# A change to a kernel

A Trainium2 kernel in raw Bass. Each change is traced through the code before it is run; then its result is given, and at the end why.

## The inputs

From the reference program:

~~~python
D_MODEL = 1024
BATCH = 1
SEQ = 1024
DEPTH = 2
N_EVEN = (DEPTH + 1) // 2
N_ODD = DEPTH // 2
DN_ALPHA = (2.0 * DEPTH) ** 0.25
DN_BETA = (8.0 * DEPTH) ** -0.25
RNN_WIDTH = D_MODEL // 2
RNN_HEADS = 8
RNN_HEAD_DIM = RNN_WIDTH // RNN_HEADS
CONV_WIDTH = 4
RG_C = 8.0
MLA_HEADS = 8
MLA_NOPE = 64
MLA_ROPE = 32
MLA_V = 64
MLA_Q_RANK = D_MODEL // 4
MLA_KV_RANK = D_MODEL // 8
MLA_WIDTH = MLA_HEADS * MLA_V
ROPE_THETA = 10000.0
Q_BLOCK = 128
AB_WIDTH = RNN_WIDTH + MLA_WIDTH
AB_IN = RNN_WIDTH + AB_WIDTH + MLA_Q_RANK + MLA_KV_RANK + MLA_ROPE
SSD_INNER = 2 * D_MODEL
SSD_HEAD_DIM = 64
SSD_HEADS = SSD_INNER // SSD_HEAD_DIM
SSD_GROUPS = 4
SSD_STATE = 128
SSD_CHUNK = 128
SSD_CONV_DIM = SSD_INNER + 2 * SSD_GROUPS * SSD_STATE
SSD_IN = SSD_INNER + SSD_CONV_DIM + SSD_HEADS
DEPTH_2 = 1
MIX_WIDTH = D_MODEL
ATTN_WIDTH = MIX_WIDTH // 2
SSM_WIDTH = MIX_WIDTH - ATTN_WIDTH
HEAD_DIM = 64
N_HEADS = ATTN_WIDTH // HEAD_DIM
BLOCK = 128
SSM_GROUP = 16
D_FF = 2816
def setup_inputs(seed=0):
    out = dict(first_inputs(seed))
    for name, value in second_inputs(seed + 1).items():
        if name != "x":
            out[name + "_2"] = value
    return out
def setup_inputs(seed=0):
    import zlib
    import numpy as np
    out = dict(_drawn_inputs(seed))
    spreads = {}
    factors = {'ab_conv_b': 2.693,
     'ab_gate_a_b': 8.0,
     'ab_gate_x_b': 8.0,
     'mla_q_norm': 8.0,
     'mla_kv_norm': 8.0,
     'ssd_conv_b': 4.148,
     'a_re_2': 200.0,
     'b_glu_2': 23.167,
     'ffn2_post_g_2': 3.542,
     'a_im_2': 33.296,
     'log_dt_2': 37.944,
     'b_re_2': 45.32,
     'b_im_2': 46.936,
     'c_re_2': 45.472,
     'c_im_2': 46.256}
    for name, (base, spread) in spreads.items():
        noise = np.random.default_rng([zlib.crc32(name.encode()), seed]).standard_normal(out[name].shape)
        drawn = base * np.exp(spread * noise) if base else spread * noise
        out[name] = __import__('jax').numpy.asarray(drawn.astype(out[name].dtype))
    for name, factor in factors.items():
        out[name] = (out[name] * factor).astype(out[name].dtype)
    return out
~~~

## The kernel

This version passes the check below. Parts that the changes do not touch are left out, as marked.

~~~python
import math
from contextlib import ExitStack
import numpy as np
import concourse.bass as bass
from concourse import mybir
F32 = mybir.dt.float32
F32R = mybir.dt.float32r
I32 = mybir.dt.int32
ALU = mybir.AluOpType
ACT = mybir.ActivationFunctionType
P = 128
SEQ = 1024
# ... lines 13 to 15 left out
HALF = 512
# ... lines 17 to 22 left out
SSD_INNER, SSD_HEADS, SSD_GROUPS, SSD_P = 2048, 32, 4, 64
# ... lines 24 to 35 left out
B_IN = 0
B_OUT = B_IN + 16
B_DT = B_OUT + KT
B_SSD = B_DT + 1
SSD_BLOCKS = 18
B_FFN1 = B_SSD + SSD_GROUPS * SSD_BLOCKS
SSD_AHEAD = 3
# ... lines 43 to 52 left out
SSD_OUT = frozenset(b for (_, kind, _), b in SSD_AT.items() if kind == "out")
# ... lines 54 to 56 left out
MIX_HEAD = 6
B_MIX = B_FFN1 + FFN_BLOCKS
B_GLU = B_MIX + 16 + MIX_HEAD
B_MIXOUT = B_GLU + 4
# ... lines 61 to 64 left out
    at = 0
# ... lines 66 to 95 left out
def _build(nc, ctx, ins, out):
# ... lines 97 to 102 left out
    def at(name, kib, shape, dt=F32):
        return nc.alloc_sbuf_tensor_at(name, shape, dt, offset=base + int(kib * 1024))
    WS = at("WS", 0, [P, 2, 1024])
    WH = at("WH", 8, [P, 2, 1024], F32R)
    WL = at("WL", 16, [P, 2, 1024], F32R)
    IDENT = at("IDENT", 24, [P, P])
    ONES = at("ONES", 24.5, [P, P])
    GT = at("GT", 25, [P, P])
    LE = at("LE", 25.5, [P, P])
    CMASK = at("CMASK", 26, [P, P])
    VT = at("VT", 26.5, [P, VEC_COLS])
    SM = at("SM", 28.25, [P, 320])
    EP = at("EP", 29.65625, [P, 24])
    EDX = at("EDX", 29.75, [P, TT, SSD_HEADS])
# ... lines 117 to 144 left out
    YFIRST = at("YFIRST", 29.75, [P, HALF])
# ... lines 146 to 204 left out
    ZH = at("ZH", 160, [P, 4, SEQ], F32R)
    ZF = at("ZF", 96, [P, 4, SEQ])
    ZL = at("ZL", 112, [P, 4, SEQ], F32R)
# ... lines 208 to 211 left out
    SQPS = [None] + [at(f"SQP{u}", 156 if u == 2 else 192, [P, 2, HALF]) for u in (1, 2, 3)]
    RPS = [None] + [at(f"RP{u}", 188 if u == 2 else 196, [P, 2, HALF]) for u in (1, 2, 3)]
    SQQ = [at("SQQ0", 204, [P, HALF]), at("SQQ1", 29.75, [P, HALF])]
# ... lines 215 to 217 left out
    P1S, U3S, S1F, S2F = (at(n, 16 + 2 * k, [P, HALF]) for k, n in enumerate(("P1S", "U3S", "S1F", "S2F")))
    U2S, S3F = (at(n, 60 + 2 * k, [P, HALF]) for k, n in enumerate(("U2S", "S3F")))
    PH = at("PH", 32, [P, 7, HALF], F32R)
    PL = at("PL", 46, [P, 7, HALF], F32R)
    TQH = at("TQH", 128, [P, 16, HALF], F32R)
    TQL = at("TQL", 160, [P, 16, HALF], F32R)
    XLF = at("XLF", 96, [P, KT, SEQ])
    TQF = at("TQF", 160, [P, 16, HALF])
    GB = at("GB", 192, [P, 4, HALF])
    PS = [ctx.enter_context(nc.psum_tensor(f"PS{k}", [P, 1024], F32)) for k in range(2)]
    PA = ctx.enter_context(nc.psum_tensor("PA", [P, 1024], F32))
    PB = ctx.enter_context(nc.psum_tensor("PB", [P, 1024], F32))
    XRES = nc.dram_tensor("x_residual", [KT, P, SEQ], F32, kind="Internal").ap()
    HID_D = nc.dram_tensor("ffn_hidden", [2 * FT, P, HALF], F32, kind="Internal").ap()
# ... lines 232 to 243 left out
    def load_block(sp, b, src, cols=1024, i=None, per=0, kt=KT, view=None):
# ... lines 245 to 247 left out
        for dst, part in (view(WS[:, s]) if view else [(WS[:, s, 0:cols].rearrange("p (k c) -> p k c", k=kt), src)]):
# ... lines 249 to 264 left out
    LO_H, HI_H = slice(0, HALF), slice(HALF, SEQ)
    KR_BLOCK = B_IN + 15
    KR_DMAS = 8
    def load_count(b, i=None, per=0):
        n = 16 * (b // 2 + 1)
# ... lines 270 to 275 stand in the diff
        s, n = b % 2, times(b, i, per)
        ks = range(kt) if ks is None else ks
        if ks[0] == 0:
            pe.wait_ge(W_LO[s], n)
            if i is not None or n > 1:
                pe.wait_ge(PS_READ[s], n - 1)
        for k in ks:
            if after:
                after(k)
            terms = [(WH, hi), (WH, lo), (WL, hi)]
            for j, (w, x) in enumerate(terms):
                for c in ([half(0), half(1)] if h is None else [half(h)]):
                    last = nc.tensor.matmul(PS[s][0:width, c], w[:, s, k * width:(k + 1) * width], x[:, k, c],
                                            start=(k == 0 and j == 0), stop=(k == kt - 1 and j == 2))
        if ks[-1] == kt - 1:
            last.then_inc(BLOCK_DONE[s], 1)
    SQ, SUMMED, RSTD = (sem(n) for n in ("squares", "squares_summed", "rstd"))
    MROW = sem("mean_row_sums")
    NORM = {}
    at_sq = at_root = 0
    for name, kts in (("q", 2), ("kv", 1), ("ln1", 16), ("g0", 4), ("g1", 4), ("g2", 4), ("g3", 4), ("ln2", 16)):
        NORM[name] = (at_root, at_sq, kts)
        at_sq += kts
        at_root += 2 if kts == 16 else 1
    def norm_squares(act, name, x, wait=None, i=None, bufs=T):
        turn, sq0, kts = NORM[name]
# ... lines 302 to 308 left out
    def norm_rstd(act, steps, name, n, eps, i=None, bufs=T):
        turn, sq0, kts = NORM[name]
        act.wait_ge(SUMMED, sq0 + kts + (0 if i is None else i * kts))
        steps.link(nc.scalar.activation(bufs[0][:], PA[:], ACT.Ln, bias=EP[:, eps:eps + 1], scale=1.0 / n))
        nc.scalar.activation(bufs[1][:], bufs[0][:], ACT.Exp, scale=-0.5).then_inc(RSTD, 1)
    def norm_rows(pe, name, i=None, bufs=T):
        turn, sq0, kts = NORM[name]
        d_sq = 0 if i is None else i * kts
        for k in range(kts):
            pe.wait_ge(SQ, sq0 + k + 1 + d_sq)
            for h in range(2):
                last = nc.tensor.matmul(PA[:, h * HALF:(h + 1) * HALF], ONES[:], bufs[k % 2][:, h * HALF:(h + 1) * HALF],
# ... lines 321 to 326 left out
    def const_pool(pool, st):
# ... lines 328 to 330 left out
        st(ms(ONES[:], 1.0))
# ... lines 332 to 339 left out
        st(sel(out=GT[:], in_=ONES[:], compare_op=ALU.is_gt, fill=0.0, base=0, pattern=[[-1, P]], channel_multiplier=1))
        st(sel(out=LE[:], in_=ONES[:], compare_op=ALU.is_ge, fill=0.0, base=0, pattern=[[1, P]], channel_multiplier=-1))
# ... lines 342 to 351 left out
    def vec_loads():
# ... lines 353 to 366 left out
        for name, src in (("dtb", "ssd_dt_bias"), ("alog", "ssd_a_log"), ("ssd_d", "ssd_d")):
            yield vec(name, 0, SSD_HEADS), ins[src].broadcast_to([P, SSD_HEADS])
    def vecs_sync(eng, n0, n1):
        if n0 == 0:
            eng.dma_start(POSI[NOPE:NOPE + ROPE, :], ins["positions"].broadcast_to([ROPE, SEQ])).then_inc(VECS1, 16)
# ... lines 372 to 382 left out
    PAB = (PA, PB)
# ... lines 384 to 386 left out
    X_PS = (PA, PB, PS[0], PS[1], PA, PB, PA, PB)
# ... lines 388 to 398 left out
    def x_products(pe, j, h):
        if h == 0:
            pe.wait_ge(W_LO[j], 1)
        for k in range(KT):
            for i, (w, x) in enumerate(((WH, XH), (WH, XL), (WL, XH))):
                last = nc.tensor.matmul(PS[j][:, half(h)], w[:, j, k * P:(k + 1) * P], x[:, k, half(h)],
# ... lines 405 to 495 left out
        load_block(sp, KR_BLOCK, None, view=kr_view)
    def rope_tensor(pe):
# ... lines 498 to 501 left out
        nc.tensor.matmul(PB[:, 1:2], SM[0:1, P:2 * P], ONES[0:1, 0:1], start=True, stop=True).then_inc(ROPE_F, 1)
# ... lines 503 to 542 left out
    def in1_tensor(pe):
        for j in range(16):
# ... lines 545 to 550 left out
            if j == 9:
                pe.wait_ge(RG_SCALAR, rg_gated(1))
                norm_rows(pe, "q", bufs=LB)
            if j == 11:
                pe.wait_ge(RSTD, 1)
                norm_rows(pe, "kv", bufs=LB)
    def in1_scalar(act, st):
        for j in range(16):
            b = B_IN + j
            if 7 <= j < 15:
# ... lines 561 to 563 left out
                nc.scalar.activation(G[:, j - 7], PS[b % 2][:], ACT.Silu).then_inc(PS_READ[b % 2], 1)
            if j == 15:
# ... lines 566 to 568 left out
                nc.scalar.activation(T[2][RR], PS[b % 2][RS_], ACT.Copy).then_inc(SMALL_A, 1)
# ... lines 570 to 588 left out
    def in1_vector(dve, st):
        dve.wait_ge(VECS1, N_VECS1)
        for j in range(16):
# ... lines 592 to 596 left out
            elif j < 7:
                nc.vector.tensor_copy(Y[:, j], PS[b % 2][:]).then_inc(PS_READ[b % 2], 1)
# ... lines 599 to 620 left out
    RGP, RG_SCALAR, RG_VECTOR = (sem(n) for n in ("rg_products", "rg_by_scalar", "rg_by_vector"))
    def rg_gated(t):
        return 10 * (t // 2) + 2 * (t % 2) + 2
# ... lines 624 to 638 left out
    def rg_tensor(pe, t):
# ... lines 640 to 644 left out
        elif t == 2:
            pe.wait_ge(RSTD, 2)
        else:
            pe.wait_ge(RG_SCALAR, rg_gated(t - 1))
# ... lines 649 to 653 left out
    def rg_gates(act, t):
        if t == 2:
            act.wait_ge(RG_VECTOR, 4)
        for k, (dst, b) in enumerate(((RGR, "ga_b"), (RGI, "gx_b"))):
            act.wait_ge(RGP, 2 * t + k + 1)
            nc.scalar.activation(dst[:, t % 2], PAB[k][:], ACT.Sigmoid, bias=vec(b, t)).then_inc(RG_SCALAR, 1)
    def rg_decay(act, t):
# ... lines 661 to 663 left out
        act.wait_ge(RG_SCALAR, rg_gated(t))
        nc.scalar.activation(RGAA[:, t % 2], RGR[:, t % 2], ACT.Exp, scale=c).then_inc(RG_SCALAR, 1)
        act.wait_ge(RG_SCALAR, rg_decayed(t) - 1)
        nc.scalar.activation(RGR[:, t % 2], RGR[:, t % 2], ACT.Tanh, scale=c).then_inc(RG_SCALAR, 1)
    def rg_roots(act, t0):
        for t in (t0, t0 + 1):
            act.wait_ge(RG_VECTOR, 4 * (t // 2) + t % 2 + 1)
            nc.scalar.activation(RGR[:, t % 2], RGR[:, t % 2], ACT.Sqrt, scale=-1.0).then_inc(RG_SCALAR, 1)
    def rg_inputs(dve, st, t):
        v, j = nc.vector, t % 2
        dve.wait_ge(RG_SCALAR, rg_decayed(t))
# ... lines 675 to 677 left out
    def rg_scan(dve, st, t0):
        v = nc.vector
        for t in (t0, t0 + 1):
            dve.wait_ge(RG_SCALAR, rg_rooted(t))
            st.link(v.tensor_tensor(RGI[:, t % 2], RGI[:, t % 2], RGR[:, t % 2], ALU.mult))
            v.tensor_tensor_scan(Y[:, t], RGAA[:, t % 2], RGI[:, t % 2], 0.0, ALU.mult, ALU.add).then_inc(RG_VECTOR, 1)
    class Attention:
# ... lines 685 to 832 left out
        def read_out(self, dve, v):
# ... lines 834 to 836 left out
            src = PB[:, HALF:]
# ... lines 838 to 845 left out
        def norm_vector(self, dve, p, part):
# ... lines 847 to 854 left out
            src, d, r = self.first(p) if h == 0 else self.dst(p, 1), self.dst(p, h), PB[:, 0:HALF]
# ... lines 856 to 877 left out
    def q_norm_vector(dve, st):
# ... lines 879 to 881 left out
        dve.wait_ge(RSTD, 1)
        for k in range(2):
            nc.vector.scalar_tensor_tensor(Y[:, 4 + k], Y[:, 4 + k], vec("qn", k), LB[1][:], ALU.mult, ALU.mult).then_inc(QN, 1)
    def kv_norm_vector(dve, st):
        dve.wait_ge(RSTD, 2)
        nc.vector.scalar_tensor_tensor(Y[:, 6], Y[:, 6], vec("kvn"), LB[1][:], ALU.mult, ALU.mult).then_inc(QN, 1)
    def mla_loads(sp, st):
# ... lines 889 to 891 left out
        sp.wait_ge(PS_READ[KR_BLOCK % 2], times(KR_BLOCK))
# ... lines 893 to 911 left out
    def chunk_bank(i, c):
        return PB[:, LO_H] if i else (PS[0][:, LO_H], PS[0][:, HI_H], PS[1][:, LO_H], PS[1][:, HI_H], PB[:, LO_H], PB[:, HI_H])[c]
# ... lines 914 to 916 left out
    def project(pe, i, c):
        bank, order = chunk_bank(i, c), chunk_order(i)
# ... lines 919 to 930 left out
        if c < 4:
            pe.wait_ge(WQL[c // 2], 64 * i + 64)
            for kt in range(2):
                last = nc.tensor.matmul(bank, WUQ[:, c // 2, kt], Y[:, 4 + kt, h], start=(kt == 0), stop=(kt == 1))
        else:
            for s in range(2):
                pe.wait_ge(WQL[s], 64 * i + 64)
            last = nc.tensor.matmul(bank, WK[:].rearrange("p s c -> p (s c)"), Y[:, 6, h], start=True, stop=True)
        last.then_inc(QKP, 1)
    def project_scalar(act, i, c):
        bank, h, t = chunk_bank(i, c), half(c % 2), (i + 1) % 2
        act.wait_ge(QKP, 6 * i + chunk_order(i).index(c) + 1)
        if c < 4:
            nc.scalar.activation(QT[t][0:NOPE, c // 2, h], bank[0:NOPE], ACT.Copy)
            nc.scalar.activation(RTMP[RR, c // 2, h], bank[RS_], ACT.Copy).then_inc(QKC, 1)
        else:
            nc.scalar.activation(KTT[t][0:NOPE, 0, h], bank[0:NOPE], ACT.Copy)
            nc.scalar.activation(KTT[t][0:NOPE, 1, h], bank[NOPE:P], ACT.Copy).then_inc(QKC, 1)
    def project_vector(dve, st, i, c):
# ... lines 950 to 952 left out
        bank, h, t, s = chunk_bank(i, c), half(c % 2), (i + 1) % 2, c // 2
        dve.wait_ge(QKC, 6 * i + chunk_order(i).index(c) + 1)
        st(tt(QT[t][RR, s, h], bank[RR], COS[RR, h], ALU.mult))
# ... lines 956 to 967 left out
    def mla_beside_scalar(act, v):
        for _, i, c in mla_chunks(v):
            project_scalar(act, i, c)
    def mla_between(dve, st, v):
        if v < 4 * TT:
            for _, i, c in mla_chunks(v):
# ... lines 974 to 977 left out
    mla.before_norm = mla_before_norm
    mla.ready, mla.beside, mla.beside_scalar, mla.between = mla_ready, mla_beside, mla_beside_scalar, mla_between
    def mla_tensor(pe):
        pe.wait_ge(QN, 3)
# ... lines 982 to 987 stand in the diff
        for t in range(TT):
            if t >= 2:
                pe.wait_ge(VCOP, t - 1)
            nc.tensor.matmul(PA[:, half(t % 2)].rearrange("p (h c) -> p h c", h=MLA_HEADS), Y[:, 6, t * P:(t + 1) * P],
# ... lines 992 to 998 left out
    def mla_scalar(act):
# ... lines 1000 to 1002 left out
        for t in range(TT):
            act.wait_ge(VPROD, t + 1)
            nc.scalar.activation(VTOK[:, t], PA[:, half(t % 2)], ACT.Copy).then_inc(VCOP, 1)
        mla.scalar(act, 0, 4 * TT)
    def mla_vector(dve, st):
        v = nc.vector
        dve.wait_ge(PS_READ[KR_BLOCK % 2], times(KR_BLOCK))
# ... lines 1010 to 1042 left out
        for k in range(KT):
            act.wait_ge(GHI, k + 1)
            nc.scalar.activation(HH[:, k], T[k % 2][:], ACT.Copy).then_inc(XHI, 1)
    w_ab_out = ins["ab_w_out"][0].rearrange("(k p) c -> p k c", p=P)
    def out1_sync(sp):
# ... lines 1048 to 1053 stand in the diff
        for m in range(KT):
            b = b0 + m
            dve.wait_ge(BLOCK_DONE[b % 2], times(b))
            nc.vector.tensor_tensor(ACC[:, m], ACC[:, m], PS[b % 2][:], ALU.add).then_inc(PS_READ[b % 2], 1)
            if m == KT - 1:
# ... lines 1059 to 1074 left out
    def ln_vector(dve, st, turn, name, g, split):
# ... lines 1076 to 1081 left out
        for h in range(2):
            c = half(h)
            dve.wait_ge(RSTD, NORM[name][0] + h + 1)
# ... lines 1085 to 1092 left out
        if split:
            for k in range(KT):
                if k == 0:
                    dve.wait_ge(X_OK, 4 * KT)
# ... lines 1097 to 1102 stand in the diff
        for h in range(2):
            for k in range(KT):
                pe.wait_ge(SQ, sq0 + KT * h + k + 1)
                nc.tensor.matmul(PA[:, half(h)], ONES[:], SQB[:, k, half(h)], start=(k == 0), stop=(k == KT - 1)).then_inc(SUMMED, 1)
# ... lines 1107 to 1109 left out
    def ln_rstd(act, st, name, h):
        c = half(h)
        act.wait_ge(SUMMED, NORM[name][1] + KT * (h + 1))
        st.link(nc.scalar.activation(T[0][:, c], PA[:, c], ACT.Ln, bias=EP[:, EPS5:EPS5 + 1], scale=1.0 / D))
        nc.scalar.activation(T[1][:, c], T[0][:, c], ACT.Exp, scale=-0.5).then_inc(RSTD, 1)
# ... lines 1115 to 1140 left out
    def dt_sync(sp):
        load_block(sp, B_DT, w_ssd[:, :, SSD_INNER + SSD_CONV:], cols=KT * SSD_HEADS)
    def row_products(pe, b, k, h, width, last):
        s = b % 2
        for j, (w, x) in enumerate(((WH, XH), (WH, XL), (WL, XH))):
            i_ = nc.tensor.matmul(PS[s][0:width, half(h)], w[:, s, k * width:(k + 1) * width], x[:, k, half(h)],
                                  start=(k == 0 and j == 0), stop=(k == KT - 1 and j == 2))
        if last:
            i_.then_inc(BLOCK_DONE[s], 1)
    def dt_tensor(pe, part):
        if part == 0:
            first = SSD_AT[0, "in", 0]
# ... lines 1153 to 1158 stand in the diff
                    if k < KT:
                        pe.wait_ge(X_OK, 2 * KT + KT * h + k + 1)
                        row_products(pe, B_DT, k, h, SSD_HEADS, h == 1 and k == KT - 1)
                    if k >= late:
                        row_products(pe, first, k - late, h, P, h == 1 and k - late == KT - 1)
        elif part == 1:
            pe.wait_ge(PS_READ[B_DT % 2], times(B_DT))
            for t in range(TT):
                last = nc.tensor.transpose(PB[:, t * SSD_HEADS:(t + 1) * SSD_HEADS], DTR[0:SSD_HEADS, t * P:(t + 1) * P],
# ... lines 1168 to 1173 stand in the diff
            nc.tensor.matmul(PA[:, HALF:HALF + N_DT], GT[:], adt, start=True, stop=True)
            nc.tensor.matmul(PB[:, 0:N_DT], ONES[:], adt, start=True, stop=True)
            for a in range(2):
                last = nc.tensor.matmul(PB[:, HALF + a * P:HALF + (a + 1) * P], adt[:, a * P:(a + 1) * P], LE[:], start=True, stop=True)
            last.then_inc(DTP, 1)
    def dt_vector(dve, st, part):
# ... lines 1180 to 1182 left out
        if part == 0:
            dve.wait_ge(BLOCK_DONE[B_DT % 2], times(B_DT))
            v.tensor_copy(DTR[0:SSD_HEADS], PS[B_DT % 2][0:SSD_HEADS]).then_inc(PS_READ[B_DT % 2], 1)
            split_lo(dve, B_DT + 2, cols=cols_of(B_DT + 2))
        elif part == 1:
            dve.wait_ge(DTT_T, 1)
            st.link(v.tensor_tensor(DTT[:], PB[:, 0:N_DT].rearrange("p (t c) -> p t c", t=TT),
                                    vec("dtb", 0, 32).unsqueeze(1).broadcast_to([P, TT, SSD_HEADS]), ALU.add))
# ... lines 1191 to 1193 left out
        elif part == 2:
# ... lines 1195 to 1200 left out
            v.scalar_tensor_tensor(ADT[:], DTT[:], -1.0, vec("alog", 0, 32).unsqueeze(1).broadcast_to([P, TT, SSD_HEADS]),
                                   ALU.mult, ALU.mult).then_inc(SMALL_V, 1)
        else:
            dve.wait_ge(SMALL_A, DTD)
            st(v.tensor_tensor(EDX[:], EDX[:], DTT[:], ALU.mult))
            st.link(v.scalar_tensor_tensor(flat(NCS), PA[:, 0:N_DT], -1.0, s, ALU.mult, ALU.add))
            v.tensor_copy(EP[:, 3:4], EP[:, 0:1]).then_inc(SMALL_V, 1)
    def dt_scalar(act, part):
        if part == 0:
            split_hi(act, B_DT + 2, cols=cols_of(B_DT + 2))
# ... lines 1211 to 1215 left out
        else:
# ... lines 1217 to 1219 left out
            nc.scalar.activation(CSROW[:].rearrange("p a l -> p (a l)"), PB[:, HALF:HALF + 2 * P], ACT.Copy).then_inc(SMALL_A, 1)
            for dst, src in ((ECS, PA[:, 0:N_DT]), (EDX, PA[:, HALF:HALF + N_DT]), (CDEC, PB[:, 0:N_DT])):
# ... lines 1222 to 1226 left out
    (SSILU, STURN, SCOPY, SCB, SDEC, SMR, SYO, SYD, SST, SXDD, SSK, SPREV, SYT_OK,
     SYTURN, SGATED, SNS, SYGH, SYGL, CS_OUT) = (sem("ssd_" + n) for n in (
# ... lines 1229 to 1239 left out
    def of_group(t, g, c):
        return t[:, c, g * HPG:(g + 1) * HPG].unsqueeze(2).broadcast_to([P, HPG, SSD_P])
    heads = lambda t: t.rearrange("p (h c) -> p h c", h=HPG)
    def ssd_load(sp, g, kind, j):
        b = SSD_AT[g, kind, j]
        if kind == "out":
            src = w_ssd_out[g * GW:(g + 1) * GW, j * P:(j + 1) * P].rearrange("(k p) c -> p k c", p=P)
            load_block(sp, b, src, cols=512, kt=4)
# ... lines 1248 to 1255 left out
    def ssd_load_sums(sp, g, c):
# ... lines 1257 to 1265 left out
        src = CS_D[r:r + HPG, :].rearrange("h l -> (h l)").unsqueeze(0).broadcast_to([P, HPG * P])
        sp.dma_start(DEC[n % 2][:].rearrange("p h l -> p (h l)"), src).then_inc(CS_IN[n % 2], 16)
    def ssd_sync(sp):
        for j in range(SSD_AHEAD):
            ssd_load(sp, 0, "in", j)
        for g in range(SSD_GROUPS):
            after = ([(g + 1, "in", j) for j in range(SSD_AHEAD)] if g + 1 < SSD_GROUPS else []) + [(g, "out", m) for m in range(KT)]
# ... lines 1273 to 1280 left out
            for c in range(2, TT):
                ssd_load_sums(sp, g, c)
                if c % 2 == 0:
                    ssd_load(sp, *after[c // 2 - 1])
            for what in after[3:]:
                ssd_load(sp, *what)
    def cols_of(b):
        return 512 if b in SSD_OUT or B_GLU <= b < B_MIXOUT else 1024
    def ssd_tensor(pe):
# ... lines 1290 to 1294 left out
        for g in range(SSD_GROUPS):
# ... lines 1296 to 1309 left out
                ssd_turn_back(pe, g, f)
            if ahead:
                ssd_in(pe, g + 1, 0, range(4, KT))
            pe.wait_ge(SGATED, 4 * g + 3)
            norm_rows(pe, f"g{g}")
# ... lines 1315 to 1320 stand in the diff
    def ssd_in(pe, g, j, ks=None):
        block_products(pe, SSD_AT[g, "in", j], XH, XL, ks=ks)
    def ssd_gate_part(pe, g, n):
        block_products(pe, SSD_AT[g, "z", n // 2], XH, XL, ks=range(4 * (n % 2), 4 * (n % 2) + 4))
# ... lines 1325 to 1334 left out
    def ssd_turn_back(pe, g, f):
        if f == 0:
            pe.wait_ge(SYT_OK, TT * g + TT)
        if f >= 2:
            pe.wait_ge(SGATED, 4 * g + f - 1)
# ... lines 1340 to 1342 left out
    def ssd_scan_tensor(pe, g):
        pe.wait_ge(SCOPY, 5 * g + 5)
        pe.wait_ge(SSILU, 6 * g + 6)
        for c in range(TT):
# ... lines 1347 to 1351 left out
            if c:
                pe.wait_ge(SPREV, 7 * g + c)
                nc.tensor.matmul(PA[:, 0:GW], CT[:, tok], PREV[:], start=True, stop=True).then_inc(SYO, 1)
            if c < TT - 1:
# ... lines 1356 to 1361 stand in the diff
            for h in range(HPG):
                last = nc.tensor.matmul(PB[:, HALF + h * SSD_P:HALF + (h + 1) * SSD_P], DEC[n % 2][:, h],
                                        XTOK[:, c, h * SSD_P:(h + 1) * SSD_P], start=True, stop=True)
            last.then_inc(SYD, 1)
    def ssd_scalar(act, st):
# ... lines 1367 to 1372 left out
        for g in range(SSD_GROUPS):
# ... lines 1374 to 1383 left out
            for c in range(TT):
                if c < TT - 1:
                    ssd_decay(act, g, c + 1)
                if c % 2 == 0:
                    b = SSD_AT[g, "z", c // 2]
                    act.wait_ge(BLOCK_DONE[b % 2], times(b))
                    nc.scalar.activation(ZT[:, c // 2], PS[b % 2][:], ACT.Silu).then_inc(PS_READ[b % 2], 1)
                    split_hi(act, b + 2, cols=cols_of(b + 2))
            norm_squares(act, f"g{g}", lambda k: ZT[:, k], wait=lambda k: act.wait_ge(SGATED, 4 * g + k + 1))
# ... lines 1393 to 1425 left out
    def ssd_vector(dve, st):
# ... lines 1427 to 1434 left out
        for g in range(SSD_GROUPS):
# ... lines 1436 to 1438 left out
            for c in range(TT):
# ... lines 1440 to 1442 left out
                v.tensor_tensor(DEC[n % 2][:], DEC[n % 2][:], PB[:, 0:P].unsqueeze(1).broadcast_to([P, HPG, P]),
                                ALU.mult).then_inc(SMR, 1)
                if c:
                    ssd_add_diagonal(dve, g, c - 1)
                    dve.wait_ge(SYO, 7 * g + c)
                    st.link(v.tensor_tensor(heads(YOS[:]), heads(PA[:, 0:GW]), of_group(ECS, g, c), ALU.mult))
                if c < TT - 1:
                    dve.wait_ge(SST, 7 * g + c + 1)
                    if c == 0:
                        v.tensor_copy(PREV[:], PA[:, HALF:HALF + GW]).then_inc(SPREV, 1)
                    else:
                        dve.wait_ge(SPSC, 6 * g + c)
                        v.tensor_tensor(PREV[:], PREV[:], PA[:, HALF:HALF + GW], ALU.add).then_inc(SPREV, 1)
# ... lines 1456 to 1462 left out
            for f in range(4):
                dve.wait_ge(SYTURN, 4 * g + f + 1)
                v.tensor_tensor(ZT[:, f], ZT[:, f], PAB[f % 2][:], ALU.mult).then_inc(SGATED, 1)
            if ahead:
                ssd_conv(dve, st, g + 1, 0)
            dve.wait_ge(RSTD, NORM[f"g{g}"][0] + 1)
# ... lines 1469 to 1480 left out
            for m in range(KT):
                b = SSD_AT[g, "out", m]
                dve.wait_ge(BLOCK_DONE[b % 2], times(b))
                v.tensor_tensor(ACC[:, m], ACC[:, m], PS[b % 2][:], ALU.add).then_inc(PS_READ[b % 2], 1)
# ... lines 1485 to 1490 left out
    def ssd_add_diagonal(dve, g, c):
        dve.wait_ge(SYD, TT * g + c + 1)
        nc.vector.tensor_tensor(SYT[:, c], SYT[:, c], PB[:, HALF:HALF + GW], ALU.add).then_inc(SYT_OK, 1)
# ... lines 1494 to 1498 left out
    def ssd_pool(pool):
# ... lines 1500 to 1502 left out
        for g in range(SSD_GROUPS):
# ... lines 1504 to 1506 left out
            skip = vec("ssd_d", g * HPG, HPG).unsqueeze(2).broadcast_to([P, HPG, SSD_P])
# ... lines 1508 to 1522 left out
    P_SQ, P_SUM, P_ROWS, P_RSTD = (sem("post_" + n) for n in ("squares", "summed", "rows", "rstd"))
# ... lines 1524 to 1557 left out
    def post_rows(pe, u, h):
        pe.wait_ge(P_SUM, 14 * (u - 1) + 7 * h + 7)
        nc.tensor.matmul(PA[:, half(h)], ONES[:], RPS[u][:, h], start=True, stop=True).then_inc(P_ROWS, 1)
    def post_log(act, st, u, h):
        act.wait_ge(P_ROWS, 2 * (u - 1) + h + 1)
        st.link(nc.scalar.activation(RPS[u][:, h], PA[:, half(h)], ACT.Ln, bias=EP[:, EPS6:EPS6 + 1], scale=1.0 / D))
    def post_exp(act, u, h):
        nc.scalar.activation(RPS[u][:, h], RPS[u][:, h], ACT.Exp, scale=-0.5).then_inc(P_RSTD, 1)
# ... lines 1566 to 1568 left out
    def post_apply(dve, u, h, rows):
        if rows and rows[0] == 0:
            dve.wait_ge(P_RSTD, 2 * (u - 1) + h + 1)
# ... lines 1572 to 1604 left out
    def pre_rows(pe, u, h):
        pe.wait_ge(Q_SUM, 14 * u + 7 * h + 7)
        nc.tensor.matmul(PB[:, half(h)], ONES[:], RPRE[:, half(h)], start=True, stop=True).then_inc(Q_ROWS, 1)
# ... lines 1608 to 1622 left out
    def tail_tensor(pe, u, hi, lo, kt, ready):
        for h in range(2):
            for m in range(KT):
                block_products(pe, tail_block(u, h, m), hi, lo, kt=kt, after=ready if h == 0 and m == 0 else None, h=h)
# ... lines 1627 to 1633 left out
    def tail_vector(dve, u, add):
        v = nc.vector
        for h in range(2):
            for m in range(KT):
                b, c = tail_block(u, h, m), half(h)
                dve.wait_ge(BLOCK_DONE[b % 2], times(b))
                if add:
                    i_ = v.tensor_tensor(ACC[:, m, c], ACC[:, m, c], PS[b % 2][:, c], ALU.add)
                else:
                    i_ = v.tensor_copy(ACC[:, m, c], PS[b % 2][:, c])
# ... lines 1644 to 1673 left out
                        pre_sum(pool, u, 0, k)
        spill_pool(pool, u, 0)
    def head_tensor(pe, u, j):
        if j == 0 and u:
# ... lines 1678 to 1683 stand in the diff
            post_apply(dve, u, 1, HEAD_POST.get(j, ()))
        for k in head_low(u, j):
            pre_low(dve, u, 1, k)
    def head_scalar(act, st, u, j):
# ... lines 1688 to 1748 left out
    QUAD_OF = {A11: "B11", S2: "T2", S1: "T1", S3: "T3", A12: "B21", A22: "T4", S4: "B22"}
    BANKS = ((PS[0][:, LO_H], PS[0][:, HI_H], PS[1][:, LO_H]), (PS[1][:, HI_H], PA[:, LO_H], PA[:, HI_H]))
    BANK_OF = {A11: 0, S2: 1, S1: 2, S3: 1, A12: 0, A22: 1, S4: 2}
# ... lines 1752 to 1756 left out
    class Rows:
        def __init__(self, part, kind):
            self.part, self.kind = part, kind
        def __getitem__(self, at_):
            _, k, c = at_
            return quad(self.kind, HID_AT[PART_PAIRS[self.part][k // 2]])[:, 2 * (k % 2) + c.start // HALF]
# ... lines 1763 to 1778 left out
    def ffn_sync(sp, turn, b0, w_in, w_out):
# ... lines 1780 to 1809 left out
        for n, nf in enumerate(FFN_PARTS):
            for m in range(KT if n < 2 else 2 * KT):
# ... lines 1812 to 1814 left out
                load_block(sp, out_block(b0, n, m), src, cols=nf * P, kt=nf)
# ... lines 1816 to 1842 left out
    def quads_tensor(pe, turn, b0):
        for b in (b0 + 4 * FFN_HEAD - 2, b0 + 4 * FFN_HEAD - 1):
            pe.wait_ge(PS_READ[b % 2], times(b))
        for n in range(QUADS):
            g, banks = QUADS * turn + n, BANKS[n % 2]
            for j in range(7):
# ... lines 1849 to 1861 left out
                hi, lo, bank = quad("hi", QUAD_OF[j]), quad("lo", QUAD_OF[j]), banks[BANK_OF[j]]
                for k in range(4):
                    for t, (w, x) in enumerate(((PH, hi), (PH, lo), (PL, hi))):
                        last = nc.tensor.matmul(bank, w[:, j, k * P:(k + 1) * P], x[:, k],
# ... lines 1866 to 1868 left out
    def ffn_tensor(pe, turn, b0):
        u = 2 * turn
        for h in range(2):
            for j in range(2 * FFN_HEAD):
                b = b0 + 2 * FFN_HEAD * h + j
                if turn == 0 and h == 0 and j == 1:
# ... lines 1875 to 1886 stand in the diff
                               after=rows_ready(pe, turn, part) if m == 0 else None)
        tail_tensor(pe, u + 1, Rows(2, "hi"), Rows(2, "lo"), FFN_PARTS[2], rows_ready(pe, turn, 2))
    def token_sums_scalar(act, turn, part):
        u = 2 * turn
# ... lines 1891 to 2022 left out
    def ffn_hidden(dve, turn, b, f, h, last):
# ... lines 2024 to 2028 left out
        v.tensor_tensor(T[0][:, d], PS[g][:, c], RPRE[:, c], ALU.mult).then_inc(PS_READ[g], 1)
# ... lines 2030 to 2034 left out
        v.tensor_tensor(T[1][:, d], PS[u][:, c], RPRE[:, c], ALU.mult).then_inc(PS_READ[u], 1)
# ... lines 2036 to 2176 left out
    def mix_tensor(pe):
# ... lines 2178 to 2184 left out
        for j in range(MIX_HEAD, 16):
            block_products(pe, mix_block(j), XH, XL)
            if j == 6:
                pe.wait_ge(S5L, 16 * 8)
                pe.wait_ge(P_RSTD, 2)
# ... lines 2190 to 2193 left out
            if 9 <= j < 13:
                f, b = j - 9, mix_block(j - 1)
                if f == 0:
                    pe.wait_ge(Q_RSTD, 4)
                    pe.wait_ge(S5_COPIES, S5CC + 2)
# ... lines 2199 to 2204 left out
    def mix_scalar(act, st):
# ... lines 2206 to 2212 left out
        for j in range(16):
# ... lines 2214 to 2220 left out
            if j == 6:
                act.wait_ge(S5_PRODUCTS, S5CT + 1)
                for r in range(2):
                    src = PA[0:64].rearrange("p (k q r c) -> p k q r c", k=2, q=S5_Q, r=2)[:, :, :, r]
                    nc.scalar.activation(CC[64 * r:64 * r + 64], src, ACT.Copy).then_inc(S5_COPIES, 1)
            if j == 15:
                act.wait_ge(SMALL_V, MULT1)
                nc.scalar.activation(LOGC[:], PA[:], ACT.Ln).then_inc(SMALL_A, 1)
# ... lines 2229 to 2232 left out
    def mix_vector(dve, st):
        tt = nc.vector.tensor_tensor
        for h in range(2):
            dve.wait_ge(Q_RSTD, 2 + h + 1)
            for j in range(MIX_HEAD):
                b, c = mix_block(j, h), half(h)
                dve.wait_ge(BLOCK_DONE[b % 2], times(b))
                tt(mix_dst(j)[:, c], PS[b % 2][:, c], RPRE[:, c], ALU.mult).then_inc(PS_READ[b % 2], 1)
# ... lines 2241 to 2328 left out
    S5_PRODUCTS, S5_COPIES, S5_RESULTS = sem("s5_products"), sem("s5_copies"), sem("s5_results")
    S5CT, S5GT, S5S, S5K, S5Yp = 0, 1, 5, 7, 11
    S5CC, S5GIN, S5KC, S5YC = 0, 2, 6, 10
    S5V, S5YZ, S5GLU, MIXL = 0, 4, 12, 16
# ... lines 2333 to 2385 left out
    def toe_loads(eng):
        eng.wait_ge(S5POOL, 3)
        for h in range(2):
            g = slice(16 * h, 16 * h + 16)
            eng.wait_ge(S5_COPIES, S5KC + 2 * h + 2)
            for j in range(S5_T):
                eng.dma_start(TOE[16 * j:16 * j + 16, g, 16 * j:], K0S[0:16, g, 0:P - 16 * j]).then_inc((UD, S5TOE)[h], 16)
    def y_stores(eng, k):
        y = Y_D.rearrange("(g c) (j n) -> j c g n", c=S5_CH, j=S5_T)
        g = slice(8 * k, 8 * k + 8)
        eng.wait_ge(S5_COPIES, S5YC + 2 * k + 2)
# ... lines 2397 to 2465 left out
    def s5_outputs(dve, st, i):
        tt = nc.vector.tensor_tensor
        L, q = st.link, slice(4 * i, 4 * i + 4)
        if i == 0:
            dve.wait_ge(S5_COPIES, S5CC + 2)
# ... lines 2471 to 2484 left out
    def s5_powers(dve, st, part):
# ... lines 2486 to 2509 left out
        elif part == 2:
            over_c = lambda t: t.unsqueeze(2).broadcast_to([P, S5_Q, S5_CH])
# ... lines 2512 to 2519 left out
    def s5_vector(dve, st):
# ... lines 2521 to 2523 left out
        L(v.tensor_copy(RMT[:], XX.unsqueeze(2).broadcast_to([P, S5_Q, S5_N])))
        L(v.memset(RMT[:, :, 0:1], 0.0))
        sr, si = SR[:].rearrange("p q n -> p (q n)"), SI[:].rearrange("p q n -> p (q n)")
        for h, (pr, pi) in enumerate(((PA, PB), (PS[0], PS[1]))):
# ... lines 2528 to 2536 left out
        for k in range(4):
# ... lines 2538 to 2545 left out
            v.tensor_copy(EP[:, 3:4], EP[:, 0:1]).then_inc(S5_RESULTS, 1)
        dve.wait_ge(S5_RESULTS, S5V + 4)
        for m in range(2):
            split_lo(dve, B_GLU + m, cols=512)
        for k in range(4):
            dve.wait_ge(S5YL[k], YL_BASE[k] + 16)
            stt(S5Y[:, k], MU[:, k], vec("dsk", k), S5Y[:, k], ALU.mult, ALU.add).then_inc(S5_RESULTS, 1)
            dve.wait_ge(S5ACT, 2 * k + 2)
            tt(ZL[:, k], ZF[:, k], ZH[:, k].bitcast(F32), ALU.subtract).then_inc(S5_RESULTS, 1)
        for m in range(4):
            b = B_GLU + m
            dve.wait_ge(PS_READ[b % 2], times(b))
            tt(ACC[:, 4 + m], ZF[:, m], T[m % 2][:], ALU.mult).then_inc(S5_RESULTS, 1)
            split_lo(dve, b + 2, cols=cols_of(b + 2))
        dve.wait_ge(S5_RESULTS, S5GLU + 4)
        for k in range(KT):
            dve.wait_ge(S5ACT, S5MIXED + k + 1)
            tt(XL[:, k], ACC[:, k], XH[:, k].bitcast(F32), ALU.subtract).then_inc(S5_RESULTS, 1)
        tail_vector(dve, 2, False)
    def s5_scalar(act, st):
        for k in range(4):
            act.wait_ge(S5_PRODUCTS, S5GT + k + 1)
            nc.scalar.activation(GIN[:, 4 * k:4 * k + 4].rearrange("p q r m -> p (q r m)"), PAB[k % 2][:], ACT.Copy).then_inc(S5_COPIES, 1)
        for k in range(4):
            act.wait_ge(S5_PRODUCTS, S5K + k + 1)
            nc.scalar.activation(s5_half(K0S, k)[0:16], s5_bank(k)[0:16], ACT.Copy).then_inc(S5_COPIES, 1)
        def copy_y(k):
            for r in range(2):
# ... lines 2574 to 2576 left out
                nc.scalar.activation(dst, src, ACT.Copy).then_inc(S5_COPIES, 1)
        def gelu(k):
            act.wait_ge(S5_RESULTS, S5YZ + 2 * k + 1)
            nc.scalar.activation(by_place(ZF[:, k]), S5Y[:, k].rearrange("p (j n) -> p n j", j=S5_T), ACT.Gelu_apprx_tanh).then_inc(S5ACT, 1)
            act.wait_ge(S5ACT, 2 * k + 1)
            nc.scalar.activation(ZH[:, k], ZF[:, k], ACT.Copy).then_inc(S5ACT, 1)
        copy_y(0)
        copy_y(1)
        act.wait_ge(S5_RESULTS, S5V + 4)
        for m in range(2):
            split_hi(act, B_GLU + m, cols=512)
# ... lines 2588 to 2594 left out
        for m in range(4):
            b = B_GLU + m
            act.wait_ge(BLOCK_DONE[b % 2], times(b))
            if m >= 2:
                act.wait_ge(S5_RESULTS, S5GLU + m - 1)
            nc.scalar.activation(T[m % 2][:], PS[b % 2][:], ACT.Sigmoid, bias=vec("bglu", m)).then_inc(PS_READ[b % 2], 1)
            split_hi(act, b + 2, cols=cols_of(b + 2))
        for k in range(KT):
            if k >= 4:
                act.wait_ge(S5_RESULTS, S5GLU + k - 3)
            nc.scalar.activation(XH[:, k], ACC[:, k], ACT.Copy).then_inc(S5ACT, 1)
        tail_scalar(act, st, 2)
    def s5_tensor(pe):
        pe.wait_ge(NORM_Y, 16)
        pe.wait_ge(S5LD, 64)
        for k in range(4):
            if k >= 2:
                pe.wait_ge(S5_COPIES, S5GIN + k - 1)
# ... lines 2613 to 2617 left out
        pe.wait_ge(S5_COPIES, S5GIN + 4)
        pairs = ((PA, PB), (PS[0], PS[1]))
# ... lines 2620 to 2636 left out
                                                start=(ri == 0), stop=(ri == 1))
                        if t == 7 and ri == 1:
                            last.then_inc(S5_PRODUCTS, 1)
        for k in range(4):
# ... lines 2641 to 2646 stand in the diff
                q, c = 4 * k + t, slice((4 * (k % 2) + t) * P, (4 * (k % 2) + t + 1) * P)
                y = [pair[r][:, c] for r in range(2)]
                for r in range(2):
                    nc.tensor.matmul(y[r], TOE[:, 2 * q + r], UG[:, 2 * q + r], start=True, stop=False)
                for ri, s in enumerate((VR, VI)):
                    for r in range(2):
                        rows = slice(64 * r, 64 * r + 64)
                        last = nc.tensor.matmul(y[r], CA[rows, ri, q, 1:].rearrange("p k c -> p (k c)"), s[rows, q],
# ... lines 2655 to 2664 stand in the diff
            sp.wait_ge(BLOCK_DONE[b % 2], times(b))
        sp.dma_start(RE[:].rearrange("p (h q) n -> p h q n", h=2), RATE_D[0].rearrange("h p q n -> p h q n")).then_inc(S5LD, 16)
        sp.dma_start(RI[:].rearrange("p (h q) n -> p h q n", h=2), RATE_D[1].rearrange("h p q n -> p h q n")).then_inc(S5LD, 16)
        sp.wait_ge(S5POOL, 1)
# ... lines 2669 to 2672 left out
        for m in range(2):
            load_block(sp, B_GLU + m, wg[:, :, m * P:(m + 1) * P], cols=512, kt=4)
# ... lines 2675 to 2682 left out
        for m in range(2, 4):
            load_block(sp, B_GLU + m, wg[:, :, m * P:(m + 1) * P], cols=512, kt=4)
# ... lines 2685 to 2689 left out
    OUT_BANKS = (PB, PS[0], PS[1], PA)
# ... lines 2691 to 2694 left out
    def out_residual(pe, i):
        if i == 0:
            pe.wait_ge(RESID, RES_COUNT[3])
        if i == 1:
            pe.wait_ge(P_RSTD, 5)
# ... lines 2700 to 2716 left out
    def out_scaled(pe, i):
# ... lines 2718 to 2723 left out
        if i == 3:
            pe.wait_ge(P_RSTD, 6)
# ... lines 2726 to 2728 left out
    def out_tensor(pe):
        out_scaled(pe, 0)
        pe.wait_ge(P_SUM, 14 * 2 + 7 + 7)
        for i in range(4):
            last = nc.tensor.matmul(PA[:, i:i + 1], RPS[3][:, 1, i * P:(i + 1) * P], ONES[:, 0:1], start=True, stop=True)
# ... lines 2734 to 2736 left out
    def out_vector(dve):
        dve.wait_ge(P_RSTD, 6)
# ... lines 2739 to 2741 left out
    def out_scalar(act, st):
        act.wait_ge(P_ROWS, 6)
        st.link(nc.scalar.activation(SM[:, 0:4], PA[:, 0:4], ACT.Ln, bias=EP[:, EPS6:EPS6 + 1], scale=1.0 / D))
        nc.scalar.activation(SM[:, 4:8], SM[:, 0:4], ACT.Exp, scale=-0.5).then_inc(P_RSTD, 1)
# ... lines 2746 to 2755 left out
    def _(sp):
# ... lines 2757 to 2767 left out
    def _(pool):
# ... lines 2769 to 2792 left out
    def _(pe):
# ... lines 2794 to 2799 left out
        ln_tensor(pe, 1, "ln2")
# ... lines 2801 to 2807 left out
    def _(act):
# ... lines 2809 to 2824 left out
    def _(dve):
# ... lines 2826 to 2854 left out
~~~

## The check

Each version is built for the chip and then run in the instruction-level simulator with its race detector on. The run must end, and the outputs must be finite and agree with the reference within bounds. A version can fail by a data race, a semaphore race, a deadlock, NaN or inf, wrong values, a read of memory that it has not written, or a refusal by the build. The simulator fills memory that was never written with NaN and refuses most reads of bytes that still belong to an earlier tile.

## Change 1, to the kernel above

~~~diff
--- before.py
+++ after.py
@@ -270,6 +270,9 @@
         if b >= KR_BLOCK and b % 2 == KR_BLOCK % 2:
             n += 16 * (KR_DMAS - 1)
         return n if i is None else n + i * (8 * per)
+    def keep_busy(bank, n):
+        for _ in range(n):
+            nc.tensor.matmul(bank[:, 0:2 * P].rearrange("p (r c) -> p r c", r=2), ONES[:], ONES[:].unsqueeze(1).broadcast_to([P, 2, P]), start=True, stop=True)
     def half(h):
         return slice(0, SEQ) if h is None else slice(h * HALF, (h + 1) * HALF)
     def block_products(pe, b, hi, lo, kt=KT, i=None, per=0, after=None, width=P, h=None, ks=None):
@@ -982,6 +985,9 @@
         for c in FIRST_ORDER:
             if c in (0, 2):
                 b = KR_BLOCK - 1 if (KR_BLOCK - 1) % 2 == c // 2 else KR_BLOCK
+                if b == KR_BLOCK:
+                    pe.wait_ge(RG_SCALAR, rg_gated(3))
+                    keep_busy(PA, 9)
                 pe.wait_ge(PS_READ[c // 2], times(b))
             project(pe, 0, c)
         pe.wait_ge(WKVL, 16)
@@ -1048,6 +1054,7 @@
         for m in range(KT):
             load_block(sp, B_OUT + m, w_ab_out[:, :, m * P:(m + 1) * P])
     def out1_tensor(pe):
+        keep_busy(PA, 8)
         for m in range(KT):
             block_products(pe, B_OUT + m, HH, HL, after=(lambda k: pe.wait_ge(X_OK, TT + k + 1)) if m == 0 else None)
     def acc_vector(dve, st, b0, turn):
@@ -1097,6 +1104,7 @@
                 st(v.tensor_scalar(ACC[:, k], ACC[:, k], DN_ALPHA, None, ALU.mult))
     def ln_tensor(pe, turn, name):
         sq0 = NORM[name][1]
+        keep_busy(PA, 4)
         pe.wait_ge(LN_VECTOR, LN_TURN * turn + MSUM + 1)
         for h in range(2):
             nc.tensor.matmul(PB[:, half(h)], ONES[:], T[2][:, half(h)], start=True, stop=True).then_inc(MROW, 1)
@@ -1153,6 +1161,7 @@
             for b in (B_DT, first):
                 pe.wait_ge(W_LO[b % 2], times(b))
                 pe.wait_ge(PS_READ[b % 2], times(b) - 1)
+            keep_busy(PS[B_DT % 2], 5)
             for h in range(2):
                 late = KT // 2 * h
                 for k in range(KT + late):
@@ -1168,6 +1177,7 @@
                                            IDENT[0:SSD_HEADS, 0:SSD_HEADS])
             last.then_inc(DTT_T, 1)
         else:
+            keep_busy(PA, 8)
             pe.wait_ge(SMALL_V, DTA)
             adt = ADT[:].rearrange("p t h -> p (t h)")
             nc.tensor.matmul(PA[:, 0:N_DT], LE[:], adt, start=True, stop=True)
@@ -1315,6 +1325,9 @@
             if ahead:
                 ssd_in(pe, g + 1, 1)
                 ssd_in(pe, g + 1, 2)
+            else:
+                pe.wait_ge(SGATED, 4 * g + 4)
+                keep_busy(PB, 14)
             for m in range(KT):
                 block_products(pe, SSD_AT[g, "out", m], YGH, YGL, kt=4,
                                after=(lambda k: pe.wait_ge(SYGL, 4 * g + k + 1)) if m == 0 else None)
@@ -1356,6 +1369,8 @@
                 pe.wait_ge(SXDD, 7 * g + c + 1)
                 nc.tensor.matmul(PA[:, HALF:HALF + GW], BTOK[:, c], XDD[c % 2][:], start=True, stop=True).then_inc(SST, 1)
                 ssd_gate_part(pe, g, c + 1)
+            else:
+                keep_busy(PA[:, HALF:], 6)
             pe.wait_ge(SMR, n + 1)
             if c:
                 pe.wait_ge(SYT_OK, n)
@@ -1678,6 +1693,8 @@
             post_rows(pe, u, 1)
             pre_rows(pe, u, 0)
         if j == 6:
+            if u == 2:
+                keep_busy(PA, 9)
             pre_rows(pe, u, 1)
     def head_vector(dve, u, j):
         if u:
@@ -1875,12 +1892,18 @@
                     block_products(pe, b, XH, XL, h=h, ks=range(0, 2))
                     pre_rows(pe, 0, 0)
                     block_products(pe, b, XH, XL, h=h, ks=range(2, KT))
+                    pe.wait_ge(RSTD, NORM["ln2"][0] + 2)
+                    keep_busy(PA, 15)
                 else:
+                    if turn and h == 0 and j == MIX_HEAD:
+                        pe.wait_ge(P_RSTD, 2 * u)
+                        keep_busy(PA, 12)
                     block_products(pe, b, XH, XL, after=x_half_ready(pe, u, h) if j == 0 else None, h=h)
                 if h == 0:
                     head_tensor(pe, u, j)
         quads_tensor(pe, turn, b0)
         pe.wait_ge(SNAP, 6 * (QUADS * turn + QUADS - 1) + 4)
+        keep_busy(PS[1], 6)
         for part in range(2):
             for m in range(KT):
                 block_products(pe, out_block(b0, part, m), Rows(part, "hi"), Rows(part, "lo"), kt=FFN_PARTS[part],
@@ -2641,6 +2664,8 @@
             h, pair = k // 2, pairs[k // 2]
             if k % 2 == 0:
                 pe.wait_ge(S5_COPIES, S5KC + 2 * h + 2)
+                if k == 0:
+                    keep_busy(PA, 11)
                 pe.wait_ge((UD, S5TOE)[h], (16, 0)[h] + 16 * S5_T)
             pe.wait_ge(S5_RESULTS, S5V + k + 1)
             for t in range(4):
@@ -2655,10 +2680,17 @@
                                                 start=False, stop=(ri == 1))
                         if t == 3 and ri == 1:
                             last.then_inc(S5_PRODUCTS, 1)
+        pe.wait_ge(S5_COPIES, S5YC + 4)
+        keep_busy(PA, 8)
         pe.wait_ge(S5_COPIES, S5YC + 8)
         for m in range(4):
-            block_products(pe, B_GLU + m, ZH, ZL, kt=4, after=(lambda k: pe.wait_ge(S5_RESULTS, S5YZ + 2 * k + 2)) if m == 0 else None)
+            block_products(pe, B_GLU + m, ZH, ZL, kt=4, after=(lambda k: glu_input(pe, k)) if m == 0 else None)
+        keep_busy(PA, 8)
         tail_tensor(pe, 2, XH, XL, KT, lambda k: pe.wait_ge(S5_RESULTS, MIXL + k + 1))
+    def glu_input(pe, k):
+        if k in (2, 3):
+            keep_busy(PA, (9, 5)[k - 2])
+        pe.wait_ge(S5_RESULTS, S5YZ + 2 * k + 2)
     def s5_sync(sp):
         wg = ins["w_glu_2"][0].rearrange("(k p) c -> p k c", p=P)
         for b in (mix_block(14), mix_block(15)):
~~~

### Trace

1. The hunks in order.
- H1: new `keep_busy(bank, n)`: n matmuls `ONES` x broadcast `ONES` into `bank[:, 0:256]`, each `start=True, stop=True`, no increment.
- H2 `mla_tensor`: waits `RG_SCALAR >= rg_gated(3)`, then 9 into PA.
- H3 `out1_tensor`: 8 into PA.
- H4 `ln_tensor`: 4 into PA, before the `LN_VECTOR` wait.
- H5 `dt_tensor` part 0: 5 into `PS[B_DT % 2]`.
- H6 `dt_tensor` last part: 8 into PA, before `SMALL_V >= DTA`.
- H7 `ssd_tensor`, last group: `SGATED >= 4g+4`, 14 into PB.
- H8 `ssd_scan_tensor`, c = TT-1: 6 into `PA[:, HALF:]`.
- H9 `head_tensor`, u = 2, j = 6: 9 into PA.
- H10 `ffn_tensor`: `RSTD` wait and 15 into PA; `P_RSTD` wait and 12 into PA; 6 into `PS[1]` after `SNAP`.
- H11 `s5_tensor`: 11, 8, 8 into PA, a new `S5_COPIES` wait, and `glu_input` with 9 and 5 into PA.

2. H1 operands. Stationary `ONES[:]` is [128,128] fp32. The moving operand is [128,2,128] with a step of 0 in a later dim; partitions come from dim 0. The output is 256 fp32 columns, 1 KiB, inside one bank: columns 0:256 of the low bank, or 512:768 of PA in H8. `ONES` is written by `st(ms(ONES[:], 1.0))` and is read by earlier matmuls such as the one in `rope_tensor`. Every value written is 128.0. The Trainium skill (PSUM) states that a first matmul clears the written-bits of its whole bank, that two engines on one bank collide even at different columns, and that matmuls complete in program order. So each site needs three things: the bank's last reader finished, no open group in it, and the next reader fed by a fresh `start=True`.

3. H2. The last PA reader before it is `rg_gates(act, 3)`, `PAB[0]`. `rg_gated(3)` = 10 + 2 + 2 = 14. Per pair of tiles ScalarE increments 4 gates, 4 decays and 2 roots, 10 in all, so t = 2 gates give 11, 12 and t = 3 gates give 13, 14 if the gates come first, as `rg_gated` encodes. The PA read is 13, below 14. The norm reads of PA (`q`, `kv`) end at `RSTD >= 2`, waited in `rg_tensor` t = 2. First-pair chunks use PS and PB only. The V products rewrite PA with their own matmuls afterwards.

4. H3. No wait is added. Who read PA last? The `VTOK` copies (`VCOP`) and whatever `Attention` does with PA. The printed attention lines use PB for `read_out` and `norm_vector`; the score banks are left out. If scores sit in PA, each ScalarE read of them feeds a value matmul that waits on it, ahead of `out1_tensor`. The deciding lines are not printed.

5. H4. For `ln1`, PA was last touched by H3's matmuls, same engine. For `ln2` the last reader is the Ln of `norm_rstd` for `g3`. The chain: Ln links to Exp, `RSTD`, `dve.wait_ge(RSTD, NORM[f"g{g}"][0] + 1)`, then `SYGL`, waited by `pe.wait_ge(SYGL, 4 * g + k + 1)` in the out blocks. The sums restart at `start=(k == 0)`.

6. H5 follows `pe.wait_ge(PS_READ[b % 2], times(b) - 1)`, the guard of the real products, and `row_products` restarts with k = 0, j = 0. `B_DT` = 24 and `first` share the loop; `row_products` for both run interleaved, so they sit on separate slots. Partitions 32:128 get 128.0 but only `[0:SSD_HEADS]` is copied.

7. H6. Last PA readers: `ln_rstd` h = 0, 1. `ln_vector` waits `RSTD` per half before producing the split, and PE waited `X_OK, 2 * KT + KT * h + k + 1` in part 0 for both halves. The cumsum then overwrites `PA[:, 0:N_DT]`.

8. H7. g = 3 waits `SGATED >= 16`. The gate products give 13..16; f = 1 and f = 3 read `PAB[1]` = PB, and 16 is f = 3. The total over four groups is 16, so the wait is reachable. The norm sums are in PA, a different tensor.

9. H8. At c = 7 the high bank was last read by the c = 6 add into `PREV`, increment `SPREV` number 7g + 7. PE passed `pe.wait_ge(SPREV, 7 * g + c)` = 7g + 7 just above. VectorE reads `PA[:, 0:GW]` at the same time: GW = 2048/4 = 512, the low bank, while the writes go to the high bank. No collision.

10. H10, turn 0. NORM turns: q 0, kv 1, ln1 2, g0..g3 4..7, ln2 8. The wait is `RSTD >= 10`, the last increment, after both Ln reads. Can it hang? The ln2 sums were issued earlier on PE and ScalarE needs only `SUMMED`; the order of ScalarE's stream is left out. The blocks write PS and `pre_rows` writes PB.

11. H10 turn 1 and H9. u = 2, j = `MIX_HEAD` = 6: `P_RSTD >= 4`. `post_exp` counts 2(u-1) + h + 1, so 3 and 4 for u = 2; 4 follows the linked Ln reads of both PA halves. `post_rows(pe, 2, 1)` is issued in `head_tensor` at an earlier j (the j condition is left out); had it been at j = 6 or later the wait would hang. H9 runs in `head_tensor(pe, 2, 6)`, after the j = 6 wait in the same trip, so it is covered by that wait. `u == 2` appears only there if the mix head passes u = 1, which `Q_RSTD, 2 + h + 1` indicates.

12. H10, `PS[1]`. The low bank belongs to `BANKS[0]`. The wait `SNAP >= 6(n_last) + 4` guards the out blocks into PS[1] and then PS[0], each with `W_LO` and `PS_READ` waits added. If the last quad is odd it uses `BANKS[1]`, and the low bank of PS[1] was drained a quad earlier. If it is even, the first out block writes that bank under the same `SNAP` wait, though a `W_LO` wait on VectorE also stands before it. `QUADS` and the `SNAP` readers are left out.

13. H11. At k = 0, `S5_COPIES >= 8` covers the K0S copies 7 and 8 of the first pair; the VectorE state reads of (PA, PB) are in omitted lines, and the K products must have waited on them before writing. The writes precede the `start=True` y groups. After the loop, `S5YC + 4` = 14 covers `copy_y(0)`, `copy_y(1)`, the pair (PA, PB); copies 15..18 read PS. `glu_input` inserts matmuls inside the open group in `PS[s]`, but clears bits only in PA's bank. The GLU and tail blocks write PS.

14. Weighing. No site shows a conflict in printed lines, and all new wait values are reachable. The riskiest provable access is H8, writing PA's high bank beside a VectorE read of the low bank: the high bank's last read is closed by `pe.wait_ge(SPREV, 7 * g + c)`, and the low bank is a different bank. H3 and the `PS[1]` site rest on omitted lines; a race there is possible, not shown. The forecast is a pass.

Verdict before the run: it passes the check (chance of passing: 66 in 100).

### Result

The version passed the check. It also gave the right result on a Trainium2 chip.

## Why change 1 passed

A near version read memory that it had not written, or went out of bounds:

~~~text
RuntimeError: Attempt to read data for sbuf tensor STEADY_54 (id: 11) accessed memory that's potentially conflicting with
  - IDENT_52 (line 104, 
~~~

From that version to this one:

~~~diff
--- before.py
+++ after.py
@@ -108,5 +108,4 @@
     IDENT = at("IDENT", 24, [P, P])
     ONES = at("ONES", 24.5, [P, P])
-    STEADY = at("STEADY", 24, [P, 2 * P])
     GT = at("GT", 25, [P, P])
     LE = at("LE", 25.5, [P, P])
@@ -274,5 +273,5 @@
     def keep_busy(bank, n):
         for _ in range(n):
-            nc.tensor.matmul(bank[:, 0:2 * P], ONES[:], STEADY[:], start=True, stop=True)
+            nc.tensor.matmul(bank[:, 0:2 * P].rearrange("p (r c) -> p r c", r=2), ONES[:], ONES[:].unsqueeze(1).broadcast_to([P, 2, P]), start=True, stop=True)
     def half(h):
         return slice(0, SEQ) if h is None else slice(h * HALF, (h + 1) * HALF)
~~~

The filler results are never used, so the risks are the moving operand, the PSUM banks and the new waits. A 256-column output needs a 256-element operand per partition, and `ONES` has 128.

The near version added `STEADY = at("STEADY", 24, [P, 2 * P])`. That is 1024 bytes per partition from 24 KiB, exactly over `IDENT` (24 to 24.5) and `ONES` (24.5 to 25). No printed line writes `STEADY`, yet `keep_busy` read `STEADY[:]`. The rule comes from the check and the message: most reads under one tensor's name of bytes that still belong to another tensor are refused. The message names `STEADY_54` and `IDENT_52` and is cut off there; whether it also lists `ONES` is not shown.

The passing line reads `ONES[:].unsqueeze(1).broadcast_to([P, 2, P])`: the same 512 bytes twice, under the name that `st(ms(ONES[:], 1.0))` wrote. `IDENT` is still declared, but `keep_busy` no longer touches its bytes.

On the PSUM side, the Trainium skill (PSUM — Partial Sum Buffer) says two engines must not use one bank and quadrant at once. Waits such as `pe.wait_ge(SPREV, 7 * g + c)` and `pe.wait_ge(SGATED, 4 * g + 4)` put the filler after the bank's last reader. The `STEADY` version on a chip: not run.

The trace in hindsight. The forecast was right. Step 2 decided it by finding the operand written under the name `ONES`; step 14 ranked H8 riskiest, whereas the near version broke at that operand. Step 11 is wrong to say the j condition of `post_rows(pe, 2, 1)` is left out: `if j == 0 and u:` is printed directly above it, so the call is issued at j = 0, before the `P_RSTD` wait at j = 6. The step's conclusion stands. Steps 4 and 12 admitted resting on left-out lines. Step 5 (PA before `ln1`), step 10 (ScalarE's order), step 12 (slot order of the out blocks) and step 13 (K products, copy sources) did too, so "all new wait values are reachable" in step 14 was partly a guess. The run settles these for the checker: no hang, no race reported at H3 or `PS[1]`. The chip gave the right result.

To carry over. When filler matmuls need a wider moving operand than an existing constant, check that the operand is read under the name that wrote its bytes: a never-written `at(...)` overlay on other tensors was refused by the simulator, while a broadcast view of the written tensor passed. At each insertion point, also find the wait that follows the last reader of the target PSUM bank.
